# A change to a kernel

A Trainium2 kernel in Tile. Each change is traced through the code before it is run; then its result is given, and at the end why.

## The inputs

From the reference program:

~~~python
D_MODEL = 1024
BATCH = 1
SEQ = 512
DEPTH = 2
N_MIXERS = 2
N_NSA_LAYERS = (DEPTH + 1) // 2
N_HGRN_LAYERS = DEPTH // 2
NSA_HEADS = 16
NSA_KV_GROUPS = 4
NSA_GROUP_SIZE = NSA_HEADS // NSA_KV_GROUPS
NSA_HEAD_DIM = D_MODEL // NSA_HEADS
NSA_Q_DIM = NSA_HEADS * NSA_HEAD_DIM
NSA_KV_DIM = NSA_KV_GROUPS * NSA_HEAD_DIM
NSA_IN_DIM = NSA_Q_DIM + 6 * NSA_KV_DIM + 3 * NSA_HEADS
CMP_BLOCK = 32
CMP_STRIDE = 16
SEL_BLOCK = 64
N_SELECT = 8
WINDOW = 512
Q_BLOCK = 32
FORCED_SCORE = 1.0e4
REL_BUCKETS = 32
REL_MAX_DISTANCE = 1024
HGRN_EXPAND = 128
HGRN_HEADS = D_MODEL // HGRN_EXPAND
HGRN_KEY_DIM = HGRN_EXPAND
HGRN_VALUE_DIM = D_MODEL // HGRN_HEADS
HGRN_F_DIM = HGRN_HEADS * HGRN_KEY_DIM
HGRN_IN_DIM = 2 * HGRN_F_DIM + 2 * D_MODEL
HGRN_CHUNK = 32
MOE_GROUPS = 4
MOE_EXPERTS_PER_GROUP = 4
MOE_EXPERTS = MOE_GROUPS * MOE_EXPERTS_PER_GROUP
MOE_TOP_K = 2
MOE_FF = 512
MOE_ROW_BLOCK = 128
NORM_EPS = 1e-6
kernel_name = 'hybrid_nsa_hgrn2_hier_moe_adaln'
def setup_inputs(seed: int = 0) -> dict:
    key = jax.random.key(seed)
    ks = jax.random.split(key, 24)
    f32 = jnp.float32
    D = D_MODEL
    def nrm(k, shape, s):
        return jax.random.normal(k, shape, f32) * s
    return {
        'x': nrm(ks[0], (BATCH, SEQ, D), 1.0),
        'c': nrm(ks[1], (BATCH, D), 1.0),
        'ada_w': nrm(ks[2], (DEPTH, 2, D, 3 * D), 0.5 * D ** -0.5),
        'ada_b': nrm(ks[3], (DEPTH, 2, 3 * D), 0.01),
        'norm_g': 1.0 + nrm(ks[4], (DEPTH, 2, D), 0.01),
        'rel_bias': nrm(ks[5], (REL_BUCKETS, NSA_HEADS), 0.5),
        'nsa_w_in': nrm(ks[6], (N_NSA_LAYERS, D, NSA_IN_DIM), D ** -0.5),
        'nsa_q_gain': 1.0 + nrm(ks[7], (N_NSA_LAYERS, NSA_HEAD_DIM), 0.01),
        'nsa_k_gain': 1.0 + nrm(ks[8], (N_NSA_LAYERS, 3, NSA_HEAD_DIM), 0.01),
        'nsa_cmp_pe': nrm(ks[9], (N_NSA_LAYERS, 2, CMP_BLOCK, NSA_HEAD_DIM), 0.02),
        'nsa_cmp_w1': nrm(ks[10], (N_NSA_LAYERS, 2, CMP_BLOCK * NSA_HEAD_DIM, NSA_HEAD_DIM),
                          (CMP_BLOCK * NSA_HEAD_DIM) ** -0.5),
        'nsa_cmp_w2': nrm(ks[11], (N_NSA_LAYERS, 2, NSA_HEAD_DIM, NSA_HEAD_DIM), NSA_HEAD_DIM ** -0.5),
        'nsa_w_out': nrm(ks[12], (N_NSA_LAYERS, NSA_Q_DIM, D), NSA_Q_DIM ** -0.5),
        'hgrn_w_in': nrm(ks[13], (N_HGRN_LAYERS, D, HGRN_IN_DIM), D ** -0.5),
        'hgrn_lower_bounds': 1.0 + nrm(ks[14], (DEPTH, HGRN_F_DIM), 0.1),
        'hgrn_out_gain': 1.0 + nrm(ks[15], (N_HGRN_LAYERS, HGRN_VALUE_DIM), 0.01),
        'hgrn_w_out': nrm(ks[16], (N_HGRN_LAYERS, D, D), D ** -0.5),
        'moe_router_group': nrm(ks[17], (DEPTH, D, MOE_GROUPS), D ** -0.5),
        'moe_router_expert': nrm(ks[18], (DEPTH, D, MOE_EXPERTS), D ** -0.5),
        'moe_w1': nrm(ks[19], (DEPTH, MOE_EXPERTS, D, MOE_FF), D ** -0.5),
        'moe_w3': nrm(ks[20], (DEPTH, MOE_EXPERTS, D, MOE_FF), D ** -0.5),
        'moe_w2': nrm(ks[21], (DEPTH, MOE_EXPERTS, MOE_FF, D), MOE_FF ** -0.5),
    }
def setup_inputs(seed=0):
    import zlib
    import numpy as np
    out = dict(_drawn_inputs(seed))
    spreads = {}
    factors = {'ada_b': 3.454,
     'norm_g': 6.011,
     'nsa_q_gain': 8.0,
     'nsa_k_gain': 8.0,
     'nsa_cmp_pe': 8.0,
     'hgrn_lower_bounds': 8.0,
     'hgrn_out_gain': 8.0}
    for name, (base, spread) in spreads.items():
        noise = np.random.default_rng([zlib.crc32(name.encode()), seed]).standard_normal(out[name].shape)
        drawn = base * np.exp(spread * noise) if base else spread * noise
        out[name] = jnp.asarray(drawn.astype(out[name].dtype))
    for name, factor in factors.items():
        out[name] = (out[name] * factor).astype(out[name].dtype)
    return out
~~~

## The kernel

This version passes the check below. Parts that the changes do not touch are left out, as marked.

~~~python
import math
from contextlib import ExitStack
import concourse.bass as bass
import concourse.tile as tile
from concourse import mybir
from concourse.masks import make_identity
from concourse._compat import with_exitstack
F32 = mybir.dt.float32
F32R = mybir.dt.float32r
BF16 = mybir.dt.bfloat16
I32 = mybir.dt.int32
AF = mybir.ActivationFunctionType
ALU = mybir.AluOpType
AX = mybir.AxisListType
T = 512
D = 1024
NT = T // 128
NK = D // 128
HEADS = 16
GROUPS = 4
DH = 64
NSA_IN = 2608
EPS = 1e-6
NEG = -1.0e30
# ... lines 25 to 31 stand in the diff
    dbg = dbg or {}
    const = ctx.enter_context(tc.tile_pool(name="const", bufs=1))
    ring = ctx.enter_context(tc.tile_pool(name="ring", bufs=RING))
    small = ctx.enter_context(tc.tile_pool(name="small", bufs=4))
    dram = ctx.enter_context(tc.tile_pool(name="dram", bufs=1, space=bass.MemoryType.DRAM))
    psum = ctx.enter_context(tc.tile_pool(name="psum", bufs=1, space=bass.MemoryType.PSUM))
    def sb(name, side="left", bufs=1):
        return tc.tile_pool(name=name, bufs=bufs, side=side, reuse_waits="tile")
    def mm_ps(name):
        return psum.tile([128, 512], F32, tag="mm", bufs=3, name=name)
    def tp_ps(name):
        return psum.tile([128, 512], F32, tag="tp", bufs=3, name=name)
    def acc_ps(name):
        return psum.tile([128, 512], F32, tag="acc", bufs=2, name=name)
    def dump(name, ap):
        if name in dbg:
            nc.sync.dma_start(out=dbg[name], in_=ap)
    def load_w(src, pool=ring):
        w = pool.tile([128, 8, 512], F32, tag="w", name="w")
        nc.sync.dma_start(out=w, in_=src)
        return w
    x_in = I["x"].rearrange("o t d -> (o t) d")
    xd = [dram.tile([T + 64, D], F32, name=f"xd{i}") for i in range(2)]
    xnd = dram.tile([T, D], F32, name="xnd")
    ident = const.tile([128, 128], F32, name="ident")
    make_identity(nc, ident)
# ... lines 58 to 61 left out
    def cs(name):
        a, n = CST[name]
        return cst[:, a:a + n]
    tri = const.tile([128, 128], BF16, name="tri")
    nc.vector.tensor_copy(tri, cs("tri"))
    ones = const.tile([128, 128], BF16, name="ones")
    nc.gpsimd.memset(ones, 1.0)
    def sigmoid_exp(dst, src):
        nc.scalar.activation(dst, src, AF.Exp, scale=-1.0)
        nc.vector.tensor_scalar(dst, dst, 1.0, None, op0=ALU.add)
        nc.vector.reciprocal(dst, dst)
    with sb("init") as init:
# ... lines 74 to 85 left out
        cols_ps = tp_ps("cols_ps")
        nc.tensor.transpose(cols_ps[:, 0:128], vecs, ident)
# ... lines 88 to 92 left out
        cond_ps = tp_ps("cond_ps")
        nc.tensor.transpose(cond_ps[:, 0:8], c8s, ident[0:8, 0:8])
# ... lines 95 to 98 left out
        for i in range(2):
            nc.scalar.dma_start(out=xd[i][T:T + 64], in_=zero)
    mods = {}
    gates = {}
    def ada_parts(l, s):
        aw = I["ada_w"][l, s]
        mod = const.tile([128, 16], F32, name=f"mod{l}{s}")
        gg = const.tile([128, 2, 128], F32, name=f"gg{l}{s}")
        mods[l, s] = mod
        gates[l, s] = gg
        def part(t, wpool=ring):
            w = load_w(aw[:, 512 * t:512 * t + 512].rearrange("(k p) n -> p k n", p=128), wpool)
            ps = acc_ps("ada_ps")
            for k in range(NK):
                for g in range(4):
                    nc.tensor.matmul(ps[32 * g:32 * g + 32, 0:128], cond[:, k:k + 1].to_broadcast([128, 32]),
                                     w[:, k, 128 * g:128 * g + 128], start=(k == 0), stop=(k == NK - 1))
            if t >= 4:
                nc.vector.tensor_add(gg[:, t - 4], ps[:, 0:128], gbias[:, 2 * l + s, t - 4])
# ... lines 118 to 120 left out
            tp = tp_ps("ada_tp")
            nc.tensor.transpose(tp[:, 0:128], row, ident)
# ... lines 123 to 125 left out
            if t >= 2:
                g0 = 96 + (2 * l + s) * 8 + 4 * (t - 2)
                nc.vector.scalar_tensor_tensor(m4, m4, 1.0, cols[:, g0:g0 + 4], op0=ALU.add, op1=ALU.mult)
        return [lambda wpool=ring, t=t: part(t, wpool) for t in range(6)]
    def gate_tokens(pool, gg):
        gb = pool.tile([128, D], F32, tag="gateb", bufs=1, name="gateb")
        for t in range(2):
            ps = tp_ps("gate_ps")
            for g in range(4):
                nc.tensor.matmul(ps[:, 128 * g:128 * g + 128],
                                 ident[:, 32 * g:32 * g + 1].to_broadcast([128, 128]),
                                 gg[:, t, :], start=True, stop=True)
            nc.vector.tensor_copy(gb[:, 512 * t:512 * t + 512], ps)
        return gb
    def rms_rows(dst, src, n):
        ss = small.tile([128, 1], F32, tag="ss", name="ss")
        nc.scalar.activation(dst, src, AF.Square, accum_out=ss)
        nc.vector.tensor_scalar(ss, ss, 1.0 / n, EPS, op0=ALU.mult, op1=ALU.add)
        rs = small.tile([128, 1], F32, tag="rs", name="rs")
        nc.gpsimd.tensor_tensor(rs, ss, mhalf, op=ALU.pow)
        nc.vector.tensor_scalar(dst, src, rs, None, op0=ALU.mult)
    def norm_T(pool, work, mod, src):
        hi = pool.tile([128, NK, T], F32R, name="hThi")
        lo = pool.tile([128, NK, T], F32R, name="hTlo")
        xn = work.tile([128, NT, D], F32, name="xn")
        for t in range(NT):
            xs = work.tile([128, D], F32, tag="xs", bufs=2, name="xs")
            nc.scalar.dma_start(out=xs, in_=src[128 * t:128 * t + 128])
            rms_rows(xn[:, t], xs, D)
        for k in range(NK):
            tp = tp_ps("h_tp")
            for t in range(NT):
                nc.tensor.transpose(tp[:, 128 * t:128 * t + 128], xn[:, t, 128 * k:128 * k + 128], ident)
            hf = work.tile([128, T], F32, tag="hf", bufs=2, name="hf")
            nc.scalar.activation(hi[:, k], tp, AF.Identity, bias=mod[:, k:k + 1], scale=mod[:, 8 + k:9 + k])
            nc.vector.tensor_scalar(hf, tp, mod[:, 8 + k:9 + k], mod[:, k:k + 1], op0=ALU.mult, op1=ALU.add)
            nc.vector.tensor_sub(lo[:, k], hf, hi[:, k].bitcast(F32))
        return hi, lo
    def split_w(pool, w, n, bufs=9, scale=None):
        res = []
        for k in range(NK):
            a = pool.tile([128, 512], F32R, tag="whi", bufs=bufs, name="whi")
            b = pool.tile([128, 512], F32R, tag="wlo", bufs=bufs, name="wlo")
            if scale is None:
                nc.scalar.activation(a[:, :n], w[:, k, :n], AF.Copy)
                nc.vector.tensor_sub(b[:, :n], w[:, k, :n], a[:, :n].bitcast(F32))
            else:
                nc.scalar.activation(a[:, :n], w[:, k, :n], AF.Copy, scale=scale)
                nc.vector.scalar_tensor_tensor(b[:, :n], w[:, k, :n], scale, a[:, :n].bitcast(F32),
                                               op0=ALU.mult, op1=ALU.subtract)
            res.append((a, b))
        return res
    def proj_tok(h, ws, n, consume):
        hi, lo = h
        for t in range(NT):
            ps = mm_ps("proj_ps")
            ts = slice(128 * t, 128 * t + 128)
            for k in range(NK):
                a, b = ws[k]
                nc.tensor.matmul(ps[:, :n], hi[:, k, ts], a[:, :n], start=(k == 0), stop=False)
                nc.tensor.matmul(ps[:, :n], hi[:, k, ts], b[:, :n], start=False, stop=False)
                nc.tensor.matmul(ps[:, :n], lo[:, k, ts], a[:, :n], start=False, stop=(k == NK - 1))
            consume(t, ps)
    def out_proj(pool, ot, wdram, gate_b, src, consume, scale=None):
        ws = []
        for nh in range(2):
            w = load_w(wdram[:, 512 * nh:512 * nh + 512].rearrange("(k p) n -> p k n", p=128))
            ws.append(split_w(pool, w, 512, bufs=16, scale=scale))
        hi, lo = ot
        for t in range(NT):
            xs = pool.tile([128, D], F32, tag="xs", bufs=2, name="xs")
            nc.scalar.dma_start(out=xs, in_=src[128 * t:128 * t + 128])
            ts = slice(128 * t, 128 * t + 128)
            for nh in range(2):
                ps = mm_ps("out_ps")
                for k in range(NK):
                    a, b = ws[nh][k]
                    nc.tensor.matmul(ps, hi[:, k, ts], a, start=(k == 0), stop=False)
                    nc.tensor.matmul(ps, hi[:, k, ts], b, start=False, stop=False)
                    nc.tensor.matmul(ps, lo[:, k, ts], a, start=False, stop=(k == NK - 1))
                y = pool.tile([128, 512], F32, tag="yres", bufs=2, name="yres")
                cs = slice(512 * nh, 512 * nh + 512)
                nc.vector.tensor_mul(y, ps, gate_b[:, cs])
                nc.vector.tensor_add(xs[:, cs], xs[:, cs], y)
            consume(t, xs)
    def nsa(l, src, begin, ada0, fill):
        win = I["nsa_w_in"][0]
        with ExitStack() as st:
            otp = st.enter_context(sb("ot"))
            othi = otp.tile([128, 8, T], F32R, name="othi")
            otlo = otp.tile([128, 8, T], F32R, name="otlo")
            with ExitStack() as s2:
                nsa_heads(l, src, win, othi, otlo, s2, ada0, fill)
            dump("othi", othi.bitcast(F32))
# ... lines 220 to 222 left out
            out_proj(wk, (othi, otlo), I["nsa_w_out"][0], gate_b, src, consume)
    def nsa_heads(l, src, win, othi, otlo, st, ada0, fill):
# ... lines 225 to 234 left out
        nc.vector.scalar_tensor_tensor(gkq, gkq, DH ** -0.5, qg[:, None, :].to_broadcast([128, 3, DH]),
                                       op0=ALU.mult, op1=ALU.mult)
        tabd = dram.tile([HEADS, TBL], F32, name="tabd")
        with sb("first") as wk:
# ... lines 239 to 244 left out
            for a in range(0, TBL, 512):
                b = min(TBL, a + 512)
                ps = tp_ps("tab_ps")
# ... lines 248 to 253 left out
            h = norm_T(pool, wk, mods[l, 0], src)
        dump("hThi", h[0].bitcast(F32))
        def rms_heads(wk, ps, nb, nh):
# ... lines 257 to 260 left out
            nc.vector.tensor_reduce(out=ss[:, :m], in_=sq[:, :m * DH].rearrange("p (h d) -> p h d", d=DH),
                                    op=ALU.add, axis=AX.X)
            nc.vector.tensor_scalar(ss[:, :m], ss[:, :m], 1.0 / DH, EPS, op0=ALU.mult, op1=ALU.add)
            rs = small.tile([128, 8], F32, tag="rs8", name="rs8")
            nc.gpsimd.tensor_tensor(rs[:, :m], ss[:, :m], mhalf.to_broadcast([128, m]), op=ALU.pow)
            n = wk.tile([128, 8, DH], F32, tag="qn", bufs=2, name="qn")
            nc.vector.tensor_mul(n[:, :m].rearrange("p (b h) d -> p b h d", b=nb),
                                 ps.rearrange("p b (h d) -> p b h d", d=DH),
                                 rs[:, :m].rearrange("p (b h) -> p b h", b=nb)[:, :, :, None]
                                 .to_broadcast([128, nb, nh, DH]))
            return n
        def khl_of(wk, n, nh, gain):
            nb = len(gain)
            for b, gi in enumerate(gain):
                hs = slice(b * nh // nb, (b + 1) * nh // nb)
                nc.vector.tensor_mul(n[:, hs], n[:, hs], gkq[:, gi:gi + 1, :].to_broadcast([128, nh // nb, DH]))
# ... lines 277 to 282 left out
        with sb("cmp") as cp:
            w1 = cp.tile([128, 2, 16, DH], F32, name="cw1")
            for kind in range(2):
                nc.scalar.dma_start(out=w1[:, kind],
# ... lines 287 to 298 left out
            pep = tp_ps("pe_ps")
            nc.tensor.transpose(pep[:, 0:32], pe, ident[0:32, 0:32])
# ... lines 301 to 304 left out
            ws = split_w(cp, w, 512, bufs=8)
            proj_tok(h, ws, 512, lambda t, ps: nc.scalar.activation(kv[:, t], ps, AF.Copy))
            ws = split_w(cp, wg, 48, bufs=8)
            g0 = cp.tile([128, NT, 48], F32, name="g0")
            proj_tok(h, ws, 48, lambda t, ps: sigmoid_exp(g0[:, t], ps[:, 0:48]))
            rv = cp.tile([128, 128], F32, name="rv")
            nc.vector.tensor_copy(rv, ident[:, ::-1])
            gp = acc_ps("g_ps")
            nc.tensor.matmul(gp[:, 0:192], rv, g0.rearrange("p t c -> p (t c)"), start=True, stop=True)
            nc.vector.tensor_copy(G, gp[:, 0:192].rearrange("p (t c) -> p t c", t=NT))
            for kind in range(2):
                for g2 in range(2):
                    tp = tp_ps("x2_ps")
                    for gi in range(2):
                        g = 2 * g2 + gi
                        for t in range(NT):
                            for par in range(2):
                                nc.tensor.matmul(
                                    tp[64 * par:64 * par + 64, 256 * gi + 64 * t:256 * gi + 64 * t + 64],
                                    kv[:, t, 256 * kind + 64 * g:256 * kind + 64 * g + 64],
                                    ident[:, par::2], start=True, stop=True)
                    nc.vector.tensor_copy(x2[:, kind, 2 * g2:2 * g2 + 2, 0:256],
                                          tp.rearrange("p (g u) -> p g u", g=2))
            hp = acc_ps("cmp_ps")
            for c in range(16):
                for kind in range(2):
                    nc.tensor.matmul(hp[64 * kind:64 * kind + 64, 0:160].rearrange("p (g n) -> p g n", g=5),
                                     w1[:, kind, c, :], x2[:, kind, :, c:c + 249:8],
# ... lines 333 to 337 left out
            nc.vector.tensor_scalar(hid, hp[:, 0:128], hpe, None, op0=ALU.add)
            sigmoid_exp(sg, hid)
            nc.vector.tensor_mul(hid, hid, sg)
            cps = acc_ps("cmp2_ps")
# ... lines 342 to 344 left out
            tp = tp_ps("kc_tp")
            for v in range(2):
                nc.tensor.transpose(tp[:, 128 * v:128 * v + 128], khl[:, 0, DH * v:DH * v + 128], ident)
# ... lines 348 to 353 left out
            dump("kc", n[:, 0])
            dump("vcp", vcp)
        for half in range(2):
            with sb("qkv") as qp:
                kT = qp.tile([128, 2, 2, 2, T], F32R, name="kT")
                V = qp.tile([128, NT, 2, 2, DH], F32, name="V")
                qT = qp.tile([128, 8, T], F32R, name="qT")
                with sb("proj") as wk:
# ... lines 362 to 366 left out
                    ws = split_w(wk, w, 512)
                    def kv_done(t, ps):
# ... lines 369 to 371 left out
                        for v in range(2):
                            tp = tp_ps("k_tp")
                            for j in range(4):
                                nc.tensor.transpose(tp[:, 128 * j:128 * j + 128], khl[:, j, DH * v:DH * v + 128],
                                                    ident)
                            nc.any.tensor_copy(kT[:, v, :, :, 128 * t:128 * t + 128],
                                               tp.rearrange("p (b g q) -> p b g q", b=2, g=2))
                    proj_tok(h, ws, 512, kv_done)
                    w = load_w(win[:, 512 * half:512 * half + 512].rearrange("(k p) n -> p k n", p=128))
                    ws = split_w(wk, w, 512)
                    def q_done(t, ps):
# ... lines 383 to 387 left out
                        for j in range(2):
                            tp = tp_ps("q_tp")
                            for i in range(4):
                                nc.tensor.transpose(tp[:, 128 * i:128 * i + 128], qf[:, 4 * j + i, :], ident)
# ... lines 392 to 394 left out
                    proj_tok(h, ws, 512, q_done)
                with sb("attn") as at:
                    attend(at, half, qT, kT, V, kcT, vcp, G, tabd, othi, otlo, fill)
    def attend(at, half, qT, kT, V, kcT, vcp, G, tabd, othi, otlo, fill):
# ... lines 399 to 404 left out
        def compressed(g, tbs):
            sp = mm_ps("sc_ps")
# ... lines 407 to 423 left out
            nc.vector.tensor_sub(s16, s16, mx[:, :, None].to_broadcast([128, 16, 32]))
            nc.scalar.activation(s16, s16, AF.Exp)
            z = small.tile([128, 16], F32, tag="cz", bufs=2, name="cz")
            nc.vector.tensor_reduce(out=z, in_=s16, op=ALU.add, axis=AX.X)
# ... lines 428 to 432 left out
            for hh in range(4):
                nc.vector.tensor_mul(pc[:, :, hh, :], sc[:, hh],
                                     z[:, 4 * hh:4 * hh + 4, None].to_broadcast([128, 4, 32]))
            tp = tp_ps("pc_tp")
            for t in range(NT):
                nc.tensor.transpose(tp[:, 128 * t:128 * t + 128], pc[:, t].rearrange("p h n -> p (h n)"), ident)
            pct = at.tile([128, T], F32, tag="pct", bufs=2, name="pct")
            nc.any.tensor_copy(pct, tp)
            return pct
        def scores(hd, tb):
# ... lines 443 to 446 left out
            for br in range(2):
                for t in range(NT):
                    n = 128 * (t + 1)
                    sp = mm_ps("s_ps")
# ... lines 451 to 455 left out
                    nc.vector.tensor_tensor_reduce(ps, sp[:, :n], tb[:, 384 - 128 * t:512], scale=-1.0,
                                                   scalar=3.0e38, op0=ALU.add, op1=ALU.min,
# ... lines 458 to 463 left out
            for br in range(2):
                for t in range(NT):
                    ps = P[:, br, offs[t]:offs[t] + 128 * (t + 1)]
                    i = 4 * br + t
                    nc.vector.tensor_scalar(ps, ps, z[:, i:i + 1], None, op0=ALU.mult)
            return P
        for gl in range(2):
# ... lines 471 to 473 left out
            for pr in range(2):
                hd = [4 * g + 2 * pr, 4 * g + 2 * pr + 1]
                Ps = [scores(q, tbs[q % 4]) for q in hd]
                op = acc_ps("o_ps")
                for br in range(2):
                    for kc in range(NT):
                        n = 128 * (NT - kc)
                        pts = []
                        for j in range(2):
                            tp = tp_ps("p_tp")
                            for t in range(kc, NT):
                                nc.tensor.transpose(tp[:, 128 * (t - kc):128 * (t - kc) + 128],
                                                    Ps[j][:, br, offs[t] + 128 * kc:offs[t] + 128 * kc + 128], ident)
# ... lines 487 to 502 left out
    def hgrn(l, src, begin):
        win = I["hgrn_w_in"][0]
        with ExitStack() as st:
            otp = st.enter_context(sb("hot"))
            othi = otp.tile([128, 8, T], F32R, name="othi")
            otlo = otp.tile([128, 8, T], F32R, name="otlo")
            gain = otp.tile([128, 1], F32, name="gain")
            nc.scalar.dma_start(out=gain, in_=I["hgrn_out_gain"].rearrange("o (p i) -> (o p) i", i=1))
            with ExitStack() as s2:
                hgrn_heads(l, src, win, othi, otlo, s2)
            dump("othi2", othi.bitcast(F32))
# ... lines 514 to 516 left out
            out_proj(wk, (othi, otlo), I["hgrn_w_out"][0], gate_b, src, consume, scale=gain)
    def hgrn_heads(l, src, win, othi, otlo, st):
        pool = st.enter_context(sb("hgrn"))
        lbc = pool.tile([128, 3, 8], F32, name="lbc")
        with sb("hfirst") as wk:
            lb16 = wk.tile([16, 128], F32, name="lb16")
            nc.scalar.dma_start(out=lb16, in_=I["hgrn_lower_bounds"].rearrange("l (k p) -> (l k) p", p=128))
            tp = tp_ps("lb_ps")
            nc.tensor.transpose(tp[:, 0:16], lb16, ident[0:16, 0:16])
# ... lines 526 to 529 left out
            nc.vector.tensor_sub(e, e, m[:, None, :].to_broadcast([128, 2, 8]))
# ... lines 531 to 533 left out
            nc.vector.tensor_mul(e, e, m[:, None, :].to_broadcast([128, 2, 8]))
            nc.vector.tensor_add(m, e[:, 0], e[:, 1])
            nc.vector.tensor_sub(lbc[:, 0], m, e[:, 0])
            nc.vector.tensor_scalar(lbc[:, 1], lbc[:, 0], -1.0, 1.0, op0=ALU.mult, op1=ALU.add)
            h = norm_T(pool, wk, mods[l, 0], src)
        hi, lo = h
        wk = st.enter_context(sb("hwork"))
        def proj_T(ws, j):
            ps = mm_ps("projT_ps")
            c = slice(128 * j, 128 * j + 128)
            for k in range(NK):
                a, b = ws[k]
                nc.tensor.matmul(ps, a[:, c], hi[:, k], start=(k == 0), stop=False)
                nc.tensor.matmul(ps, b[:, c], hi[:, k], start=False, stop=False)
                nc.tensor.matmul(ps, a[:, c], lo[:, k], start=False, stop=(k == NK - 1))
# ... lines 549 to 552 left out
        for grp in range(2):
# ... lines 554 to 556 left out
            ws = load_split(1024 + 512 * grp)
            for j in range(4):
                hd = 4 * grp + j
                ps = proj_T(ws, j)
                K = wk.tile([128, T], F32, tag="K", bufs=4, name="K")
                TT = wk.tile([128, T], F32, tag="F", bufs=4, name="F")
                nc.scalar.activation(K, ps, AF.Sigmoid, scale=-1.0)
                nc.scalar.activation(TT, ps, AF.Sigmoid)
                nc.vector.tensor_scalar(K, K, lbc[:, 1, hd:hd + 1], None, op0=ALU.mult)
                nc.vector.tensor_scalar(TT, TT, lbc[:, 1, hd:hd + 1], lbc[:, 0, hd:hd + 1],
                                        op0=ALU.mult, op1=ALU.add)
                kf.append((K, TT))
            ws = load_split(2048 + 512 * grp)
            proj_tok(h, ws, 512, lambda t, ps: nc.scalar.activation(vS[:, t], ps, AF.Copy))
            ws = load_split(3072 + 512 * grp)
# ... lines 572 to 574 left out
            proj_tok(h, ws, 512, g_done)
            ws = load_split(512 * grp)
            heads = []
            for j in range(4):
                ps = proj_T(ws, j)
                q = wk.tile([128, T], F32, tag="q", bufs=2, name="q")
# ... lines 581 to 584 left out
    def hgrn_head(wk, q, kf, vS, j):
        K, F = kf
        Tc = wk.tile([128, 512], F32, tag="Tc", bufs=2, name="Tc")
        Q = wk.tile([128, T], F32, tag="Q", bufs=2, name="Q")
# ... lines 589 to 591 left out
        psA = acc_ps("lvA_ps")
        psB = acc_ps("lvB_ps")
        psC = tp_ps("lvC_ps")
        psD = tp_ps("lvD_ps")
# ... lines 596 to 603 left out
        for lv in range(9):
# ... lines 605 to 628 left out
            nb = T // (2 * m)
# ... lines 630 to 632 left out
            nc.vector.tensor_mul(q4[:, :, 1], q4[:, :, 1], T2[:, :, 0:1].to_broadcast([128, nb, m]))
            nc.vector.tensor_mul(k4[:, :, 0], k4[:, :, 0], T2[:, :, 1:2].to_broadcast([128, nb, m]))
# ... lines 635 to 639 left out
        hm = cs("hmask").rearrange("p (l t) -> p l t", l=6)
        nc.vector.tensor_mul(mk[:, 0:4].rearrange("p l (i t) -> p l i t", i=4),
                             psA.rearrange("p (l i t) -> p l i t", l=4, i=4),
                             hm[:, 0:4, None, :].to_broadcast([128, 4, 4, 32]))
        nc.vector.tensor_mul(mk[:, 4:6].rearrange("p l (i t) -> p l i t", i=4),
                             psB[:, 0:256].rearrange("p (l i t) -> p l i t", l=2, i=4),
                             hm[:, 4:6, None, :].to_broadcast([128, 2, 4, 32]))
        rd = wk.tile([128, 128], F32, tag="rd", bufs=1, name="rd")
        nc.vector.tensor_reduce(out=rd, in_=mk.rearrange("p l c -> p c l"), op=ALU.add, axis=AX.X)
        nc.vector.tensor_mul(AD.rearrange("p i (c t) -> p i c t", c=4),
                             rd.rearrange("p (i t) -> p i t", i=4)[:, :, None, :].to_broadcast([128, 4, 4, 32]),
                             cs("blk")[:, None, :, None].to_broadcast([128, 4, 4, 32]))
# ... lines 652 to 658 left out
        po = mm_ps("ho_ps")
# ... lines 660 to 668 left out
        nc.vector.tensor_reduce(out=ss[:, 0:NT], in_=on, op=ALU.add, axis=AX.X)
        nc.vector.tensor_scalar(ss[:, 0:NT], ss[:, 0:NT], 1.0 / 128, EPS, op0=ALU.mult, op1=ALU.add)
        rs = small.tile([128, 8], F32, tag="rs8", name="rs8")
        nc.gpsimd.tensor_tensor(rs[:, 0:NT], ss[:, 0:NT], mhalf.to_broadcast([128, NT]), op=ALU.pow)
        nc.vector.tensor_mul(on, po4, rs[:, 0:NT, None].to_broadcast([128, NT, 128]))
        return on
    def hgrn_out(wk, on, gS, j, hd, othi, otlo):
        nc.vector.tensor_mul(on, on, gS[:, :, 128 * j:128 * j + 128])
        tp = tp_ps("ho_tp")
        for t in range(NT):
            nc.tensor.transpose(tp[:, 128 * t:128 * t + 128], on[:, t], ident)
        nc.scalar.activation(othi[:, hd], tp, AF.Copy)
        nc.vector.tensor_sub(otlo[:, hd], tp, othi[:, hd].bitcast(F32))
    class Moe:
        def __init__(self, l, pool):
            self.l, self.pool = l, pool
            self.mod = mods[l, 1]
            wr = pool.tile([128, NK, 20], F32, name="wr")
# ... lines 687 to 689 left out
            wra = pool.tile([128, NK, 20], F32, name="wra")
            nc.vector.tensor_mul(wra, wr, self.mod[:, 8:16, None].to_broadcast([128, NK, 20]))
            self.wra = wra
            self.L = pool.tile([128, NT, 20], F32, name="logits")
        def tokens(self, t, xs):
            pool, l = self.pool, self.l
            r = slice(128 * t, 128 * t + 128)
            nc.scalar.dma_start(out=xd[l][r], in_=xs)
# ... lines 698 to 700 left out
            xt = pool.tile([128, NK, 128], F32, tag="rowsT", bufs=2, name="xt")
            for j in range(2):
                tp = tp_ps("xt_tp")
                for i in range(4):
                    k = 4 * j + i
                    nc.tensor.transpose(tp[:, 128 * i:128 * i + 128], xn[:, 128 * k:128 * k + 128], ident)
                nc.any.tensor_copy(xt[:, 4 * j:4 * j + 4], tp.rearrange("p (k q) -> p k q", k=4))
            ps = acc_ps("lg_ps")
            for k in range(NK):
                nc.tensor.matmul(ps[:, 0:20], self.mod[:, k:k + 1].to_broadcast([128, 128]), self.wr[:, k],
                                 start=(k == 0), stop=False)
            for k in range(NK):
                nc.tensor.matmul(ps[:, 0:20], xt[:, k], self.wra[:, k], start=False, stop=(k == NK - 1))
            nc.vector.tensor_copy(self.L[:, t], ps[:, 0:20])
        def first_max(self, src, tag):
            pool = self.rp
            b = [128, NT, 4]
            m = pool.tile([128, NT], F32, name="m_" + tag)
            nc.vector.tensor_reduce(out=m, in_=src, op=ALU.max, axis=AX.X)
            oh = pool.tile(b, F32, name="oh_" + tag)
            nc.vector.tensor_tensor(oh, src, m[:, :, None].to_broadcast(b), op=ALU.is_equal)
            nc.vector.tensor_mul(oh, oh, cs("desc")[:, None, :].to_broadcast(b))
            s = pool.tile([128, NT], F32, name="s_" + tag)
            nc.vector.tensor_reduce(out=s, in_=oh, op=ALU.max, axis=AX.X)
            nc.vector.tensor_tensor(oh, oh, s[:, :, None].to_broadcast(b), op=ALU.is_equal)
            return oh, m
        def exp_of(self, src, tag):
            pool = self.rp
            m = pool.tile([128, NT], F32, name="xm_" + tag)
            nc.vector.tensor_reduce(out=m, in_=src, op=ALU.max, axis=AX.X)
            e = pool.tile([128, NT, 4], F32, name="xe_" + tag)
            nc.vector.tensor_sub(e, src, m[:, :, None].to_broadcast([128, NT, 4]))
            nc.scalar.activation(e, e, AF.Exp)
            return e
# ... lines 735 to 743 stand in the diff
                self.route_in(rp, L)
        def route_in(self, pool, L):
            self.rp = pool
            eg = self.exp_of(L[:, :, 0:4], "g")
            ohg, gm = self.first_max(eg, "g")
            pw = pool.tile([128, NT], F32, name="pw")
            nc.vector.tensor_reduce(out=pw, in_=eg, op=ALU.add, axis=AX.X)
            nc.vector.reciprocal(pw, pw)
            nc.vector.tensor_mul(pw, pw, gm)
            pr = pool.tile([128, NT, 4, 4], F32, name="pr")
            nc.vector.tensor_mul(pr, L[:, :, 4:20].rearrange("p t (g j) -> p t j g", g=4),
                                 ohg[:, :, None, :].to_broadcast([128, NT, 4, 4]))
            le = pool.tile([128, NT, 4], F32, name="le")
            nc.vector.tensor_reduce(out=le.rearrange("p t j -> p (t j)"), in_=pr.rearrange("p t j g -> p (t j) g"),
                                    op=ALU.add, axis=AX.X)
            ee = self.exp_of(le, "e")
            oh1, v1 = self.first_max(ee, "1")
            e2 = pool.tile([128, NT, 4], F32, name="e2")
            nc.vector.scalar_tensor_tensor(e2, oh1, -2.0, ee, op0=ALU.mult, op1=ALU.add)
            oh2, v2 = self.first_max(e2, "2")
            den = pool.tile([128, NT], F32, name="den")
            nc.vector.tensor_add(den, v1, v2)
            nc.vector.reciprocal(den, den)
            nc.vector.tensor_mul(pw, pw, den)
            E, W = [], []
            for k, (oh, v) in enumerate(((oh1, v1), (oh2, v2))):
                w = pool.tile([128, NT], F32, name=f"w{k}")
                nc.vector.tensor_mul(w, pw, v)
                e = pool.tile([128, NT, 16], F32, name=f"E{k}")
                nc.vector.tensor_mul(e.rearrange("p t (g j) -> p t g j", g=4),
                                     ohg[:, :, :, None].to_broadcast([128, NT, 4, 4]),
                                     oh[:, :, None, :].to_broadcast([128, NT, 4, 4]))
                E.append(e)
                W.append(w)
            et = pool.tile([128, NT, 16], BF16, name="et")
            nc.vector.tensor_add(et, E[0], E[1])
            pf = acc_ps("pf_ps")
            for t in range(NT):
                o = pf[:, 16 * t:16 * t + 16]
                for u in range(t):
                    nc.tensor.matmul(o, ones, et[:, u], start=(u == 0), stop=False)
                nc.tensor.matmul(o, tri, et[:, t], start=(t == 0), stop=True)
# ... lines 786 to 798 stand in the diff
                nc.vector.tensor_mul(vl[:, :, 0], E[k], cs("tok")[:, :, None].to_broadcast([128, NT, 16]))
                nc.vector.tensor_copy(vl[:, :, 1], E[k])
                nc.vector.tensor_mul(vl[:, :, 2], E[k], W[k][:, :, None].to_broadcast([128, NT, 16]))
                R.append(rh)
# ... lines 803 to 822 stand in the diff
            ps = tp_ps("gh_ps")
            for h in range(2):
                for g in range(4):
                    nc.tensor.matmul(ps[64 * h:64 * h + 64, 128 * g:128 * g + 128],
                                     ident[:, 32 * g:32 * g + 1].to_broadcast([128, 64]), gg[:, h],
# ... lines 828 to 834 stand in the diff
            nc.gpsimd.indirect_dma_start(out=hg, out_offset=None, in_=xnd[:, :],
                                         in_offset=bass.IndirectOffsetOnAxis(ap=gidx, axis=0))
            hgt = pool.tile([128, NK, 128], F32, tag="rowsT", bufs=2, name="hgt")
            for j in range(2):
                tp = tp_ps("hg_tp")
                for i in range(4):
                    k = 4 * j + i
                    nc.tensor.transpose(tp[:, 128 * i:128 * i + 128], hg[:, 128 * k:128 * k + 128], ident)
                for i in range(4):
                    k = 4 * j + i
                    o, a = hgt[:, k], tp[:, 128 * i:128 * i + 128]
                    if k % 2:
                        nc.scalar.activation(o, a, AF.Identity, bias=self.mod[:, k:k + 1], scale=self.mod[:, 8 + k:9 + k])
                    else:
# ... lines 849 to 880 stand in the diff
            for i, src in enumerate((I["moe_w1"][l, e].rearrange("(k p) n -> p k n", p=128),
                                     I["moe_w3"][l, e].rearrange("(k p) n -> p k n", p=128),
                                     I["moe_w2"][l, e].rearrange("(k p) n -> p k n", p=128))):
                pool = ring if (i0 + i) % (RING + RINGB) < RING else self.wpool
                w = pool.tile([128, 8, 512], F32, tag="w", name="w")
                dst = w if i < 2 else w.rearrange("p k n -> p (k n)").rearrange("p (f n) -> p f n", f=4)
                nc.sync.dma_start(out=dst, in_=src)
                res.append(w)
            return res
        def overflow(self):
            l = self.l
            big = self.pool.tile([128, 1], F32, name="big")
            nc.vector.tensor_reduce(out=big, in_=self.count, op=ALU.max, axis=AX.X)
            bigi = self.pool.tile([128, 1], I32, name="bigi")
            nc.vector.tensor_copy(bigi, big)
            over = nc.values_load(bigi[0:1, 0:1], min_val=0, max_val=T)
            with tc.If(over > 128):
                tab = dram.tile([16, 3, 128, 8], I32, name=f"tab{l}")
                with sb("ovt") as pool:
# ... lines 900 to 914 stand in the diff
                        ws = []
                        for i, name in enumerate(("moe_w1", "moe_w3", "moe_w2")):
                            w = wp.tile([128, 8, 512], F32, name="o" + name)
                            n = 512 if i < 2 else D
                            nc.sync.dma_start(
                                out=w.rearrange("p k n -> p (k n)").rearrange("p (k n) -> p k n", n=n),
                                in_=I[name][l, bass.ds(e, 1)].rearrange("o (k p) n -> p (o k) n", p=128))
                            ws.append(w)
# ... lines 923 to 930 stand in the diff
            def begin():
                box.append(Moe(l, st.enter_context(sb("moe", side="right"))))
                return box[0].tokens
            mixer(begin)
            m = box[0]
# ... lines 936 to 947 stand in the diff
    first = ada[0, 0][0:4]
    fill = ada[0, 0][4:6] + ada[0, 1] + ada[1, 0] + ada[1, 1]
    moe(0, lambda begin: nsa(0, x_in, begin, first, fill))
    if upto == "moe0":
        return
    moe(1, lambda begin: hgrn(1, xd[0][0:T], begin))
    if out is not None:
# ... lines 955 to 961 stand in the diff
    import numpy as np
    c = np.zeros((128, CST_N), np.float32)
    p = np.arange(128)
    def put(name, v):
# ... lines 966 to 977 stand in the diff
    put("blk", p[:, None] // 32 == np.arange(4))
    return c
def _bias_onehot():
    import numpy as np
    starts = [0, 1, 2, 3, 4, 5, 6, 7, 8, 9, 10, 11, 12, 13, 14, 15, 16, 21, 27, 35, 46, 59, 77, 99, 128, 166, 216,
              280, 363, 470]
    oh = np.zeros((33, TBL), np.float32)
    for i in range(TBL):
        d = 511 - i
        oh[sum(s <= d for s in starts) - 1 if d >= 0 else 32, i] = 1.0
    return oh
_INS = ['x', 'c', 'ada_w', 'ada_b', 'norm_g', 'rel_bias', 'nsa_w_in', 'nsa_q_gain', 'nsa_k_gain', 'nsa_cmp_pe',
        'nsa_cmp_w1', 'nsa_cmp_w2', 'nsa_w_out', 'hgrn_w_in', 'hgrn_lower_bounds', 'hgrn_out_gain', 'hgrn_w_out',
        'moe_router_group', 'moe_router_expert', 'moe_w1', 'moe_w3', 'moe_w2']
def kernel(**inputs):
    import numpy as _np
    import concourse.bacc as _bacc
    import concourse.tile as _tile
    from concourse.bass_utils import run_bass_kernel_spmd as _run
    nc = _bacc.Bacc("TRN2", target_bir_lowering=False, num_devices=1)
# ... lines 998 to 1004 left out
    out = nc.dram_tensor("out_0_dram", (1, T, D), F32, kind="ExternalOutput").ap()
# ... lines 1006 to 1009 left out
~~~

## The check

Each version is built for the chip and then run in the instruction-level simulator with its race detector on. The run must end, and the outputs must be finite and agree with the reference within bounds. A version can fail by a data race, a semaphore race, a deadlock, NaN or inf, wrong values, a read of memory that it has not written, or a refusal by the build. The simulator fills memory that was never written with NaN and refuses most reads of bytes that still belong to an earlier tile. Tile gives a tile its slot at its first write; tiles of one tag take their slots in the order in which the code first writes them, while other ready work may be reordered; a deadlock over slots is found when the kernel is built.

## Change 1, to the kernel above

~~~diff
--- before.py
+++ after.py
@@ -25,7 +25,7 @@
 TBW = 912
 TBL = 1040
 RING = 2
-RINGB = 6
+RINGB = 5
 @with_exitstack
 def kernel_body(ctx: ExitStack, tc: tile.TileContext, I, out, dbg=None, upto="all"):
     nc = tc.nc
@@ -735,9 +735,10 @@
         def route(self):
             L = self.L
             self.count = self.pool.tile([128, 16], F32, name="count")
+            self.counti = self.pool.tile([128, 16], I32, name="counti")
             self.gidx = self.pool.tile([128, 16], I32, name="gidx")
-            self.sidx = [self.pool.tile([128, 16], I32, name=f"sidx{b}") for b in range(2)]
-            self.wgt = [self.pool.tile([128, 16], F32, name=f"wgt{b}") for b in range(2)]
+            self.sidx = [self.pool.tile([128, 16], I32, name=f"sidx{b}") for b in range(3)]
+            self.wgt = [self.pool.tile([128, 16], F32, name=f"wgt{b}") for b in range(3)]
             self.rank = [self.pool.tile([128, NT], F32, name=f"rank{k}") for k in range(2)]
             self.VL = [self.pool.tile([128, NT, 3, 16], F32, name=f"VL{k}") for k in range(2)]
             with sb("route") as rp:
@@ -786,13 +787,14 @@
             for t in range(NT):
                 nc.tensor.matmul(pf[:, 64:80], ones, et[:, t], start=(t == 0), stop=(t == NT - 1))
             nc.vector.tensor_copy(self.count, pf[:, 64:80])
+            nc.vector.tensor_copy(self.counti, pf[:, 64:80])
             R = []
             for k in range(2):
                 tmp = pool.tile([128, NT, 16], F32, tag="rtmp", bufs=2, name="rtmp")
                 nc.vector.tensor_mul(tmp, E[k], pf[:, 0:64].rearrange("p (t e) -> p t e", t=NT))
                 rk = self.rank[k]
                 nc.vector.tensor_reduce(out=rk, in_=tmp, op=ALU.add, axis=AX.X)
-                rh = pool.tile([128, NT, 384], F32, name=f"R{k}")
+                rh = pool.tile([128, NT, 512], F32, name=f"R{k}")
                 for t in range(NT):
                     nc.vector.tensor_scalar(rh[:, t], cs("iota"), rk[:, t:t + 1], None, op0=ALU.is_equal)
                 vl = self.VL[k]
@@ -803,20 +805,21 @@
             self.tables(pool, R, self.gidx, self.sidx, self.wgt)
         def tables(self, pool, R, gidx, sidx, wgt):
             VL = self.VL
-            tg = acc_ps("tg_ps")
+            tg = tp_ps("tg_ps")
             kt = [(k, t) for k in range(2) for t in range(NT)]
             for i, (k, t) in enumerate(kt):
                 nc.tensor.matmul(tg[:, 0:16], R[k][:, t, 0:128], VL[k][:, t, 0], start=(i == 0), stop=(i == 7))
             nc.vector.tensor_copy(gidx, tg[:, 0:16])
-            for b in range(2):
-                ts_ = acc_ps("ts_ps")
+            for b in range(3):
+                ts_ = tp_ps("ts_ps")
                 for i, (k, t) in enumerate(kt):
                     nc.tensor.matmul(ts_[:, 0:48], R[k][:, t, 128 + 128 * b:256 + 128 * b],
                                      VL[k][:, t].rearrange("p v e -> p (v e)"), start=(i == 0), stop=(i == 7))
                 oc = pool.tile([128, 16], F32, tag="oc", bufs=2, name="oc")
-                nc.vector.tensor_scalar(oc, ts_[:, 16:32], cs("dump")[:, 0:1], cs("dump")[:, 1:2],
+                i = 2 if b else 0
+                nc.vector.tensor_scalar(oc, ts_[:, 16:32], cs("dump")[:, i:i + 1], cs("dump")[:, i + 1:i + 2],
                                         op0=ALU.mult, op1=ALU.add)
-                nc.vector.scalar_tensor_tensor(sidx[b], ts_[:, 0:16], 2.0, oc, op0=ALU.mult, op1=ALU.add)
+                nc.vector.scalar_tensor_tensor(sidx[b], ts_[:, 0:16], 4.0 if b else 2.0, oc, op0=ALU.mult, op1=ALU.add)
                 nc.vector.tensor_copy(wgt[b], ts_[:, 32:48])
         def gate(self):
             gg = gates[self.l, 1]
@@ -828,7 +831,26 @@
                                      start=True, stop=True)
             self.gh = self.pool.tile([128, 512], F32, name="gh")
             nc.vector.tensor_copy(self.gh, ps)
-        def expert(self, gidx, sidx, wgt, ws):
+            ps = tp_ps("gq_ps")
+            for q in range(4):
+                for c in range(2):
+                    g = 2 * (q % 2) + c
+                    nc.tensor.matmul(ps[32 * q:32 * q + 32, 128 * c:128 * c + 128],
+                                     ident[:, 32 * g:32 * g + 1].to_broadcast([128, 32]), gg[:, q // 2],
+                                     start=True, stop=True)
+            self.gq = self.pool.tile([128, 256], F32, name="gq")
+            nc.vector.tensor_copy(self.gq, ps[:, 0:256])
+        def if_more(self, count, parts):
+            if count is None:
+                for f in parts:
+                    f()
+                return
+            with tc.tile_critical():
+                with nc.tensor.If(count > 64):
+                    parts[0]()
+                    with nc.tensor.If(count > 96):
+                        parts[1]()
+        def expert(self, gidx, sidx, wgt, ws, count=None):
             pool, l = self.pool, self.l
             w1, w3, w2 = ws
             hg = pool.tile([128, D], F32, tag="rows", bufs=2, name="hg")
@@ -849,32 +871,56 @@
                         nc.vector.tensor_scalar(o, a, self.mod[:, 8 + k:9 + k], self.mod[:, k:k + 1],
                                                 op0=ALU.mult, op1=ALU.add)
             gt = pool.tile([128, 512], F32, tag="g", bufs=2, name="g")
+            ps = mm_ps("h_ps")
+            for k in range(NK):
+                for j, w in enumerate((w1, w3)):
+                    nc.tensor.matmul(ps[64 * j:64 * j + 64, :], hgt[:, k, 0:64], w[:, k],
+                                     start=(k == 0), stop=(k == NK - 1))
+            ps2 = self.h2
+            def h_part(b):
+                for k in range(NK):
+                    for j, (w, c) in enumerate(((w1, 0), (w1, 256), (w3, 0), (w3, 256))):
+                        nc.tensor.matmul(ps2[32 * j:32 * j + 32, 256 * b:256 * b + 256],
+                                         hgt[:, k, 64 + 32 * b:96 + 32 * b], w[:, k, c:c + 256],
+                                         start=(k == 0), stop=(k == NK - 1))
+            self.if_more(count, [lambda: h_part(0), lambda: h_part(1)])
+            sl = pool.tile([64, 512], F32, tag="sl", bufs=2, name="sl")
+            nc.scalar.activation(sl, ps[0:64], AF.Silu)
+            nc.vector.tensor_mul(gt[0:64], ps[64:128], sl)
+            sl = pool.tile([64, 512], F32, tag="sl", bufs=2, name="sl2")
+            nc.scalar.activation(sl, ps2[0:64], AF.Silu)
             for b in range(2):
-                ps = mm_ps("h_ps")
-                for k in range(NK):
-                    for j, w in enumerate((w1, w3)):
-                        nc.tensor.matmul(ps[64 * j:64 * j + 64, :], hgt[:, k, 64 * b:64 * b + 64], w[:, k],
-                                         start=(k == 0), stop=(k == NK - 1))
-                sl = pool.tile([64, 512], F32, tag="sl", bufs=2, name="sl")
-                nc.scalar.activation(sl, ps[0:64], AF.Silu)
-                nc.vector.tensor_mul(gt[64 * b:64 * b + 64], ps[64:128], sl)
+                for h in range(2):
+                    nc.vector.tensor_mul(gt[64 + 32 * b:96 + 32 * b, 256 * h:256 * h + 256],
+                                         ps2[64 + 32 * h:96 + 32 * h, 256 * b:256 * b + 256],
+                                         sl[32 * h:32 * h + 32, 256 * b:256 * b + 256])
             tp = tp_ps("g_tp")
             for f in range(4):
                 nc.tensor.transpose(tp[:, 128 * f:128 * f + 128], gt[:, 128 * f:128 * f + 128], ident)
             gT = pool.tile([128, 4, 128], F32, tag="gT", bufs=2, name="gT")
             nc.any.tensor_copy(gT, tp.rearrange("p (f q) -> p f q", f=4))
             w2v = w2.rearrange("p k n -> p (k n)").rearrange("p (f n) -> p f n", f=4)
-            for b in range(2):
-                ps = mm_ps("y_ps")
+            ps = mm_ps("y_ps")
+            for f in range(4):
+                for h in range(2):
+                    nc.tensor.matmul(ps[64 * h:64 * h + 64, :], gT[:, f, 0:64], w2v[:, f, 512 * h:512 * h + 512],
+                                     start=(f == 0), stop=(f == 3))
+            ps2 = self.y2
+            def y_part(b):
                 for f in range(4):
-                    for h in range(2):
-                        nc.tensor.matmul(ps[64 * h:64 * h + 64, :], gT[:, f, 64 * b:64 * b + 64],
-                                         w2v[:, f, 512 * h:512 * h + 512], start=(f == 0), stop=(f == 3))
+                    for q in range(4):
+                        nc.tensor.matmul(ps2[32 * q:32 * q + 32, 256 * b:256 * b + 256],
+                                         gT[:, f, 64 + 32 * b:96 + 32 * b], w2v[:, f, 256 * q:256 * q + 256],
+                                         start=(f == 0), stop=(f == 3))
+            self.if_more(count, [lambda: y_part(0), lambda: y_part(1)])
+            for b in range(3):
+                w, parts = (512, 2) if b == 0 else (256, 4)
                 y = pool.tile([128, 512], F32, tag="y", bufs=4, name="y")
-                nc.vector.scalar_tensor_tensor(y, ps, wgt[b], self.gh, op0=ALU.mult, op1=ALU.mult)
-                nc.gpsimd.indirect_dma_start(out=xd[l][:, :].rearrange("t (h d) -> (t h) d", h=2),
+                src, gate = (ps, self.gh) if b == 0 else (ps2[:, 256 * b - 256:256 * b], self.gq)
+                nc.vector.scalar_tensor_tensor(y[:, :w], src, wgt[b], gate, op0=ALU.mult, op1=ALU.mult)
+                nc.gpsimd.indirect_dma_start(out=xd[l][:, :].rearrange("t (h d) -> (t h) d", h=parts),
                                              out_offset=bass.IndirectOffsetOnAxis(ap=sidx[b], axis=0),
-                                             in_=y, in_offset=None, compute_op=ALU.add)
+                                             in_=y[:, :w], in_offset=None, compute_op=ALU.add)
         def load_expert(self, e, i0):
             l = self.l
             res = []
@@ -900,15 +946,15 @@
                     for p in range(3):
                         R = []
                         for k in range(2):
-                            rh = pool.tile([128, NT, 384], F32, tag="oR", bufs=2, name="oR")
+                            rh = pool.tile([128, NT, 512], F32, tag="oR", bufs=2, name="oR")
                             for t in range(NT):
                                 nc.vector.tensor_scalar(rh[:, t], cs("iota"), 128.0 * (p + 1),
                                                         self.rank[k][:, t:t + 1], op0=ALU.add, op1=ALU.is_equal)
                             R.append(rh)
                         pk = pool.tile([128, 16, 8], I32, tag="pk", bufs=2, name="pk")
                         nc.vector.memset(pk, 0)
-                        self.tables(pool, R, pk[:, :, 0], [pk[:, :, 1 + b] for b in range(2)],
-                                    [pk[:, :, 3 + b].bitcast(F32) for b in range(2)])
+                        self.tables(pool, R, pk[:, :, 0], [pk[:, :, 1 + b] for b in range(3)],
+                                    [pk[:, :, 4 + b].bitcast(F32) for b in range(3)])
                         nc.sync.dma_start(out=tab[:, p].rearrange("e s v -> s e v"), in_=pk)
                 with sb("ovw") as wp:
                     with tc.For_i(0, 16, 1) as e:
@@ -923,8 +969,8 @@
                         for p in range(3):
                             pk = wp.tile([128, 8], I32, tag="opk", bufs=2, name="opk")
                             nc.sync.dma_start(out=pk, in_=tab[bass.ds(e, 1), p].rearrange("o s v -> (o s) v"))
-                            self.expert(pk[:, 0:1], [pk[:, 1:2], pk[:, 2:3]],
-                                        [pk[:, 3:4].bitcast(F32), pk[:, 4:5].bitcast(F32)], ws)
+                            self.expert(pk[:, 0:1], [pk[:, 1 + b:2 + b] for b in range(3)],
+                                        [pk[:, 4 + b:5 + b].bitcast(F32) for b in range(3)], ws)
     def moe(l, mixer):
         with ExitStack() as st:
             box = []
@@ -936,12 +982,17 @@
             dump(f"x{2 * l + 1}", xd[l][0:T])
             m.route()
             m.gate()
+            counts = nc.values_load_multi_w_load_instructions(m.counti[0:1, :], engines=[mybir.EngineType.PE],
+                                                              min_val=0, max_val=T)[1]
+            m.h2, m.y2 = acc_ps("h2_ps"), acc_ps("y2_ps")
+            nc.vector.memset(m.h2, 0.0)
+            nc.vector.memset(m.y2, 0.0)
             with sb("moew", bufs=RINGB) as wpool:
                 m.wpool = wpool
                 for e in range(16):
                     c = slice(e, e + 1)
                     m.expert(m.gidx[:, c], [a[:, c] for a in m.sidx], [a[:, c] for a in m.wgt],
-                             m.load_expert(e, 3 * e))
+                             m.load_expert(e, 3 * e), counts[e])
             m.overflow()
             dump(f"x{2 * l + 2}", xd[l][0:T])
     ada = {(l, s): ada_parts(l, s) for l in range(2) for s in range(2)}
@@ -955,7 +1006,7 @@
         nc.sync.dma_start(out=out.rearrange("o t d -> (o t) d"), in_=xd[1][0:T])
 CST = {}
 CST_N = 0
-for _n, _w in (("desc", 4), ("iota", 384), ("tok", 4), ("tri", 128), ("dump", 2), ("hmask", 192), ("blk", 4)):
+for _n, _w in (("desc", 4), ("iota", 512), ("tok", 4), ("tri", 128), ("dump", 4), ("hmask", 192), ("blk", 4)):
     CST[_n] = (CST_N, _w)
     CST_N += _w
 def _shape_consts():
@@ -966,12 +1017,12 @@
         a, n = CST[name]
         c[:, a:a + n] = v
     put("desc", 4 - np.arange(4))
-    r = np.arange(64)
-    put("iota", np.concatenate([p, r, r, r + 64, r + 64]))
+    put("iota", np.concatenate([p] + [p[0:64]] * 2 + [p[64:96]] * 4 + [p[96:128]] * 4))
     put("tok", p[:, None] + 128 * np.arange(4))
     put("tri", p[:, None] < p)
     d = 2 * (T + p % 64)
-    put("dump", np.stack([-d, d + p // 64], 1))
+    e = 4 * (T + p % 32)
+    put("dump", np.stack([-d, d + p // 64, -e, e + p // 32], 1))
     a, t = p[:, None] % 32, np.arange(32)
     hm = [a == t] + [(t // m == a // m + 1) & (a // m % 2 == 0) for m in (1, 2, 4, 8, 16)]
     put("hmask", np.concatenate(hm, 1))
~~~

### Trace

**Step 1. The hunks in order.**
- H1: `RINGB` 6→5, so `wpool` loses one 16 KiB slot.
- H2: new `counti` (I32); `sidx` and `wgt` get three entries.
- H3: `counti` is copied from `pf[:, 64:80]`; `R{k}` is 512 wide.
- H4: `tg` and `ts_` move from tag `acc` to `tp`; three `b` trips; new `dump` columns and factor 4.
- H5: new `gq` [128,256]; new `if_more`, which uses `tile_critical` and a PE-only `If`.
- H6: the `h` stage splits into slots 0-63 (`ps`) and slots 64-127 (`self.h2`, conditional).
- H7: the `y` stage splits likewise through `self.y2`; three scatters.
- H8: the overflow tables get 512-wide `oR` and `pk` columns 1-3 and 4-6.
- H9: `counts` is loaded on PE; `h2` and `y2` take `acc` slots and are memset to 0.
- H10: the constants `iota` (512) and `dump` (4).

**Step 2. Constants and shapes.** `iota` has 128 + 2·64 + 4·32 + 4·32 = 512 columns, matching `rh`. The slice `128+128*b:256+128*b` for b=2 is 384:512, inside. `pk` uses columns 0, 1-3 and 4-6 of 8, and both writer and reader use the same numbers. `CST_N` grows from the tuple; the allocation of `cst` is in lines left out.

**Step 3. Index tables.** For b=1, partition p stands for slot 64 + p%32 and quarter p//32.
- Occupied slot (`ts_[:,16:32]` = 1): oc = −e + e + p//32, so sidx = 4·tok + p//32, the row of that quarter in the `h=4` view.
- Empty slot: sidx = 4·(512 + p%32) + p//32, at most 4·543 + 3 = 2175, below 576·4 = 2304.
- The indices are distinct within one DMA. Empty rows land in `xd[T:T+64]`, which `nc.scalar.dma_start(out=xd[i][T:T + 64], in_=zero)` wrote.

**Step 4. `gq`.** Quadrant q, block c takes partition 32g of `gg[:, q//2]` with g = 2(q%2) + c. That is gate column 512(q//2) + 128g = 256q + 128c: q=1, c=0 gives 256; q=3, c=1 gives 896. This matches `w2v[:, f, 256*q:256*q+256]`. Each matmul is a complete group, so a later start clears only bits.

**Step 5. Do `h2` and `y2` starve the `acc` tag?** The tag has two banks, and both tiles live until `overflow` ends. The last earlier user is `pf`, whose final read is `tensor_mul(tmp, E[k], pf[:, 0:64]...)` in `route`. `tables` is called again inside `overflow`, but H4 moved it to `tp`. `expert` uses only `mm` and `tp`. Layer 1's `lvA_ps` comes after the release. No cycle forms on `acc`.

**Step 6. Weight ring.** The period is RING + RINGB = 7. Indices 0,1 go to `ring`, 2-6 to `wpool`, 7,8 to `ring`, 9-13 to `wpool`. If the slots come free in code order, index 7 (expert 2) waits on index 0 (expert 0); index 9 (expert 3) waits on index 2 (expert 0); index 47 (expert 15) waits on index 40 (expert 13). Every wait points to an earlier expert.

**Step 7. Accumulation in `h_part`.** Do the four groups clear each other? Each j writes its own quadrant, `ps2[32*j:32*j+32]`. The Trainium skill, "PSUM — Partial Sum Buffer", states that a first matmul clears the written-bits, not the data, of the bank on the quadrants it writes, and that groups in different quadrants are independent. `h_part(0)` finishes k=7 before `h_part(1)` starts, so the second start clears only bits of finished sums in columns 0:256, and their data stays. All operands span 128 rows, so one row tile is used. `y_part` has the same form with f=0..3.

**Step 8. Data flow of the upper slots.** In `h2`, quadrants 0,1 hold w1 columns 0:256 and 256:512, and quadrants 2,3 hold the same for w3.
- b=0, h=1: `gt[64:96, 256:512] = ps2[96:128, 0:256] * sl[32:64, 0:256]`, which is slots 64-95, FF columns 256:512 on both sides.
- b=1, h=0: `gt[96:128, 0:256] = ps2[64:96, 256:512] * sl[0:32, 256:512]`.
- All of `gt` is written before the transposes.
- Each multiply has one PSUM input and one SBUF input, with 32 partitions starting on quadrant boundaries, so there is no pair of SBUF inputs in different quadrants.

**Step 9. Skipped branches.** With 1024 assignments over 16 experts the mean count is 64, so both outcomes occur. A slot r ≥ 64 is occupied only if count > 64, and r ≥ 96 only if count > 96, which matches the thresholds. When a branch is skipped, `h2` and `y2` hold the memset zeros or an earlier expert's finite sums. The memsets write all 512 columns before any read, so no NaN appears. An empty slot has `wgt` = 0, so `y` is zero and goes to dump rows. The memset needs no written-bits because every group opens with `start=True`.

**Step 10. `counti` and `counts`.** `tensor_copy(self.counti, pf[:, 64:80])` writes it in `route`, before the load, and the integers convert exactly. The load names PE only, and only `nc.tensor.If` consumes the values. Sixteen values stay live on PE per layer; on the register budget the Trainium skill does not say.

**Step 11. Ordering around the critical sections.** The section holds PE instructions only. It reads `hgt`, `w1`, `w3` (or `gT`, `w2`) and writes `h2` or `y2`. Producers and readers (`activation(sl, ps2[0:64])`, the four multiplies, the `y` ops) stand outside it, and Tile schedules the section as one unit with its dependencies. Expert e+1's write of `h2` must follow expert e's reads; it is the same tile, so that edge is tracked. Inside, consecutive matmuls need only queue order: the Trainium skill, "TensorE: Matmul & The Clock Gate", states that matmuls start and end in program order. How the exit of a skipped branch is signalled lies in the builder and is not printed.

**Step 12. Bank sharing between ScalarE and VectorE.** `activation(sl, ps2[0:64])` and the multiplies touch the same bank. Each multiply reads `sl`, so it starts after the activation ends; they also use different quadrants.

**Step 13. Scatters.** b=1 and b=2 share dump indices, and b=0 reaches the same dump rows through another view. All are accumulating writes into the tile `xd[l]`, which Tile tracks as a dependency, so each waits for the one before. `y[:, :w]` is written and read over the same width; three `y` tiles per expert rotate through four slots.

**Step 14. Space and overflow.** Growth per partition: `R` 2·2 KiB, `oR` 2·2 KiB, `gq` 1 KiB, `cst` about 0.5 KiB. `wpool` frees 16 KiB. The total cannot be formed from the printed lines. In `overflow`, `count` is None, so both parts run unconditionally, on tiles already written outside the loop.

**Step 15. Weighing.** Indices, gate layout, accumulation groups and slot rotation all close on printed lines, and no fault is shown. The riskiest new access is the read of `h2` and `y2` after a skipped branch. It is closed by `nc.vector.memset(m.h2, 0.0)` and `nc.vector.memset(m.y2, 0.0)`, together with the zero `wgt` of empty slots. The remaining risk is the builder's handling of the PE-only branch and the sixteen live values, where a refusal or a race would be met first. The forecast is a pass.

Verdict before the run: it passes the check (chance of passing: 60 in 100).

### Result

The version passed the check.

## Why change 1 passed

A near version read memory that it had not written, or went out of bounds:

~~~text
RuntimeError: Attempt to read data for psum tensor h2_ps_5719 (id: 430) accessed memory that's potentially conflicting with
  - y_ps_5605 (line 41, id: 425)
~~~

From that version to this one:

~~~diff
--- before.py
+++ after.py
@@ -806,5 +806,5 @@
         def tables(self, pool, R, gidx, sidx, wgt):
             VL = self.VL
-            tg = acc_ps("tg_ps")
+            tg = tp_ps("tg_ps")
             kt = [(k, t) for k in range(2) for t in range(NT)]
             for i, (k, t) in enumerate(kt):
@@ -812,5 +812,5 @@
             nc.vector.tensor_copy(gidx, tg[:, 0:16])
             for b in range(3):
-                ts_ = acc_ps("ts_ps")
+                ts_ = tp_ps("ts_ps")
                 for i, (k, t) in enumerate(kt):
                     nc.tensor.matmul(ts_[:, 0:48], R[k][:, t, 128 + 128 * b:256 + 128 * b],
@@ -877,5 +877,5 @@
                     nc.tensor.matmul(ps[64 * j:64 * j + 64, :], hgt[:, k, 0:64], w[:, k],
                                      start=(k == 0), stop=(k == NK - 1))
-            ps2 = mm_ps("h2_ps")
+            ps2 = self.h2
             def h_part(b):
                 for k in range(NK):
@@ -906,5 +906,5 @@
                     nc.tensor.matmul(ps[64 * h:64 * h + 64, :], gT[:, f, 0:64], w2v[:, f, 512 * h:512 * h + 512],
                                      start=(f == 0), stop=(f == 3))
-            ps2 = mm_ps("y2_ps")
+            ps2 = self.y2
             def y_part(b):
                 for f in range(4):
@@ -985,4 +985,7 @@
             counts = nc.values_load_multi_w_load_instructions(m.counti[0:1, :], engines=[mybir.EngineType.PE],
                                                               min_val=0, max_val=T)[1]
+            m.h2, m.y2 = acc_ps("h2_ps"), acc_ps("y2_ps")
+            nc.vector.memset(m.h2, 0.0)
+            nc.vector.memset(m.y2, 0.0)
             with sb("moew", bufs=RINGB) as wpool:
                 m.wpool = wpool
~~~

The weakest place is the read of `ps2` after a PE branch that may be skipped: `nc.scalar.activation(sl, ps2[0:64], AF.Silu)` stands outside `if_more`, while, in the loop over the sixteen experts, the only matmuls into `ps2` stand inside `nc.tensor.If(count > 64)` and `nc.tensor.If(count > 96)`. The deciding rule is the check's: most reads of bytes that still belong to an earlier tile are refused.

The near version used `ps2 = mm_ps("h2_ps")`, a fresh tile per expert in the three-bank `mm` rotation. With a branch skipped, some or all of its columns were never written under that name. The message shows this: a read of `h2_ps_5719` conflicting with `y_ps_5605`, an earlier tile of the same tag. It does not name the reading instruction; likely it is the Silu activation.

Here `m.h2, m.y2 = acc_ps("h2_ps"), acc_ps("y2_ps")` makes both tiles live from after `route` through `overflow`, and `nc.vector.memset(m.h2, 0.0)` and `nc.vector.memset(m.y2, 0.0)` write all 512 columns unconditionally. A skipped branch then reads zeros or an earlier expert's finite sums under the tile's own name, and the zero `wgt` of empty slots cancels them. The two tiles hold both `acc` banks through `overflow`, so `tables` takes `tp_ps`; leaving it on `acc` would likely deadlock (not run). The pass settles nothing about the chip.

The trace in hindsight. Step 9 decided it: it named the skipped branch and closed it with the memsets, which is the fault the near version shows. It framed the danger as NaN; the message shows the refusal of another tile's bytes. One memset per layer is enough because the same tile then serves every expert. Step 5 explains the move to `tp`. Step 2 (`cst`) and Step 14 (space total) rested on left-out lines; Steps 10 and 11 rested on builder behaviour. The result settles, for build and simulator, the sixteen live counts, the ordering around skipped branches and the space.

To carry over. When a tile's writes move inside a runtime `If` while its reads stay outside, check that an unconditional write under the same tile name covers every byte read. If that tile is made long-lived, check that no other user of its tag needs a slot during its life beyond those the tag has left.
